# A change to a kernel

A Trainium2 kernel in raw Bass. Each change is traced through the code before it is run; then its result is given, and at the end why.

## The inputs

From the reference program:

~~~python
D_MODEL = 1024
BATCH = 1
SEQ = 512
DEPTH = 2
N_MIXERS = 2
EPS = 1e-6
POOL_WINDOWS = (2, 4, 8, 16)
N_POOL_GROUPS = len(POOL_WINDOWS)
POOL_GROUP_DIM = D_MODEL // N_POOL_GROUPS
HEAD_DIM = 64
N_HEADS = D_MODEL // HEAD_DIM
D_ATTN = N_HEADS * HEAD_DIM
ATTN_PATTERNS = ((128, 1), (512, 4), (2048, 16))
N_ATTN_GROUPS = len(ATTN_PATTERNS)
HEAD_GROUPS = tuple(N_HEADS // N_ATTN_GROUPS + (1 if g < N_HEADS % N_ATTN_GROUPS else 0) for g in range(N_ATTN_GROUPS))
ROPE_THETA = 10000.0
D_FF = -(-8 * D_MODEL // (3 * 256)) * 256
N_POOL_LAYERS = (DEPTH + 1) // 2
N_ATTN_LAYERS = DEPTH // 2
NEG_INF = -1e30
MIX_WIDTH = D_MODEL
SGU_CHUNK = 128
SGU_WIDTH = MIX_WIDTH // 2
SGU_GROUPS = 4
SGU_GROUP_DIM = SGU_WIDTH // SGU_GROUPS
ATT_WIDTH = MIX_WIDTH - SGU_WIDTH
ATT_HEAD_DIM = 64
ATT_HEADS = ATT_WIDTH // ATT_HEAD_DIM
IDX_HEADS = 4
IDX_HEAD_DIM = 64
TOPK_MAX = 256
ROPE_THETA_2 = 500000.0
ROPE_FRACTION = 4
D_FF_2 = 2816
Q_BLOCK = 128
RMS_EPS = 1e-6
def setup_inputs(seed=0):
    out = dict(first_inputs(seed))
    for name, value in second_inputs(seed + 1).items():
        if name != "x":
            out[name + "_2"] = value
    return out
def setup_inputs(seed=0):
    import zlib
    import numpy as np
    out = dict(_drawn_inputs(seed))
    spreads = {}
    factors = {'ada_b_2': 3.999,
     'norm_ffn1_2': 8.0,
     'norm_mix_2': 6.584,
     'sgu_b_2': 8.0,
     'norm_ffn2_2': 8.0,
     'final_norm_2': 2.73}
    for name, (base, spread) in spreads.items():
        noise = np.random.default_rng([zlib.crc32(name.encode()), seed]).standard_normal(out[name].shape)
        drawn = base * np.exp(spread * noise) if base else spread * noise
        out[name] = __import__('jax').numpy.asarray(drawn.astype(out[name].dtype))
    for name, factor in factors.items():
        out[name] = (out[name] * factor).astype(out[name].dtype)
    return out
~~~

## The kernel

This version passes the check below. Parts that the changes do not touch are left out, as marked.

~~~python
from contextlib import ExitStack
import numpy as np
import concourse.bass as bass
from concourse import mybir
P = 128
S = 512
D = 1024
KC = D // P
NB = S // P
DFF = 2816
NF = DFF // P
HD = 64
EPS = 1e-6
NEG = -1e30
TAKEN = -3e38
# ... lines 16 to 22 stand in the diff
ACT = mybir.ActivationFunctionType
# ... lines 24 to 30 left out
N_MOD = 9
OFF_U, OFF_VA, OFF_Q, OFF_K, OFF_V, OFF_IQ, OFF_IK, OFF_IW = 0, 512, 1024, 1536, 2048, 2560, 2816, 2880
VEC_ROWS = {}
# ... lines 34 to 36 left out
    VEC_ROWS[_name] = _at
    _at += _n
N_VEC = _at
# ... lines 40 to 42 left out
    ident = np.eye(P, dtype=np.float32)
# ... lines 44 to 62 left out
    bias = [np.where(rule, 0.0, NEG).astype(np.float32) for rule in rules]
# ... lines 64 to 69 left out
    small = np.zeros((P, 67), np.float32)
# ... lines 71 to 89 left out
def program(nc, x, norm_mix, norm_ffn, norm_final, pool_w_in, pool_w_group, pool_scale, pool_w_out,
# ... lines 91 to 93 left out
    with ExitStack() as ctx:
# ... lines 95 to 97 left out
        def place(name, shape, dt=F32, at=None):
            size = int(np.prod(shape[1:])) * 4
            if at is None:
                at = cursor[0]
                cursor[0] += (size + 31) // 32 * 32
                assert cursor[0] <= arena_at + 212480, (name, cursor[0] - arena_at)
            return nc.alloc_sbuf_tensor_at(name, shape, dt, offset=at)
        xT = place("xT", [P, KC, S])
# ... lines 106 to 110 left out
        ada_at = cursor[0]
        ada_w = place("ada_w", [P, 2, 4, 512])
        ada_acc = place("ada_acc", [P, 512])
# ... lines 114 to 121 stand in the diff
        sd_turned = place("sd_turned", [P, 2, NB])
        work_at = cursor[0]
        work = place("work", [P, 4, S])
        vec = place("vec", [P, N_VEC])
        adab = place("adab", [P, 2 * N_MOD * KC])
        mod = place("mod", [P, 2 * N_MOD * KC])
        coefs = place("coefs", [P, 2, 5, KC])
        squares = place("squares", [P, 4, P])
        small = place("small", [P, 67])
        ones = place("ones", [P, 1])
        cact = place("cact", [P, KC])
        scratch1 = place("scratch1", [P, 1])
        ada_cols = place("ada_cols", [P, S // 32])
        reg = arena_at + (cursor[0] - arena_at + 1023) // 1024 * 1024
        REG_END = reg + 2 * NF * S * 4
        assert REG_END <= arena_at + 212480, REG_END - arena_at
        ident, upper = squares[:, 0, :], squares[:, 3, :]
        quarter_sum = squares[:, 1, :]
        ada_turned = place("ada_turned", [P, S // 32, 32], at=sq_at)
        rstd_all = sumsq
# ... lines 142 to 190 left out
            ("m8", [P, 3, 8], F32)])
# ... lines 192 to 199 stand in the diff
        s_const = sem("consts_loaded")
# ... lines 201 to 207 left out
        s_x = sem("x_chunk_ready")
        s_sq = sem("square_ready")
        s_sum = sem("square_added")
        s_mean = sem("mean_ready")
        s_sd = sem("deviation_ready")
        s_rstd = sem("rstd_diagonal_ready")
        s_spread = sem("rstd_on_all_partitions")
# ... lines 215 to 217 left out
        s_actT = sem("tile_out_by_act")
# ... lines 219 to 221 left out
        s_alo = sem("act_lo_ready")
# ... lines 223 to 250 left out
        s_wT = sem("sgu_w_ready")
        s_idxmm = sem("index_scores_mm")
        s_relu = sem("index_relu_ready")
# ... lines 254 to 270 left out
        s_aw = sem("alpha_exponent_ready")
# ... lines 272 to 278 stand in the diff
        s_up = sem("up_scaled_by_rstd")
        s_wide = sem("rstd_in_sbuf")
        s_sumT = sem("head_sums_turned")
        s_sumA = sem("head_sums_in_token_order")
# ... lines 283 to 288 stand in the diff
            v = kview(w)
# ... lines 290 to 312 left out
        H0 = {name: 8 * i for i, name in enumerate(
            ["n0", "n1", "n2", "attn0", "n3", "n5", "n6", "attn1", "n7", "n8", "n9", "attn2", "n10"])}
# ... lines 315 to 324 stand in the diff
        for h in range(HEAD_GROUPS[0][1]):
# ... lines 326 to 333 left out
        DILATED = HEAD_GROUPS[0][1]
# ... lines 335 to 345 left out
        AT0, DT0, a, d = {}, {}, 0, 0
# ... lines 347 to 361 left out
        def _(sp):
# ... lines 363 to 390 left out
            for layer in range(2):
# ... lines 392 to 399 left out
                dst = raw[:, nk % RAW, :].rearrange("p (k c) -> p k c", c=P)
                ikw = kview(w)[:, :, OFF_IK:OFF_IK + HD]
                sp.dma_start(dst[:, :, 0:HD], ikw).then_inc(s_load[nk % RAW], 16)
                sp.dma_start(dst[:, :, HD:HD + IDX_HEADS], kview(w)[:, :, OFF_IW:OFF_IW + IDX_HEADS]).then_inc(s_ik2, 16)
                sp.dma_start(dst[:, :, HD + IDX_HEADS:P], ikw[:, :, IDX_HEADS:HD]).then_inc(s_ik2, 16)
# ... lines 405 to 407 left out
                for j, src in enumerate(rest):
                    load(nb + 3 + j, src, shape=256)
                by_pair = pairs_of(mix_w_out_2[layer], 0, 4)
# ... lines 411 to 417 stand in the diff
        @block.gpsimd
        def _(pool):
# ... lines 420 to 468 left out
            ada_loads(3)
# ... lines 470 to 475 stand in the diff
            steps = [0]
            def link(ins):
                steps[0] += 1
                ins.then_inc(s_act, 1)
                act.wait_ge(s_act, steps[0])
            def split_hi(nb, i=0):
# ... lines 482 to 487 left out
                if nb >= SPL:
# ... lines 489 to 504 stand in the diff
                nc.scalar.activation(h_hi[:, k, :], xT[:, k, :], ACT.Identity, scale=vec[:, r:r + 1]).then_inc(s_hhi, 1)
            def deviation(q):
                act.wait_ge(s_mean, q + 1)
# ... lines 508 to 521 stand in the diff
                    if shift is None:
                        nc.scalar.activation(h_hi[:, k, :], work[:, k % 4, :], ACT.Copy).then_inc(s_hhi, 1)
                    else:
                        if k == 0:
                            act.wait_ge(s_mod, 18 if shift < 72 else 36)
                        nc.scalar.activation(h_hi[:, k, :], work[:, k % 4, :], ACT.Identity,
                                             bias=mod[:, shift + k:shift + k + 1]).then_inc(s_hhi, 1)
# ... lines 529 to 534 stand in the diff
                nb, at, dt, aa = N0[f"ffn{f}"], AT0[f"ffn{f}"], DT0[f"ffn{f}"], ACT0[f]
                def body(i, first=False):
                    split_hi(nb + 2, i)
                    split_hi(nb + 3, i)
                    if first:
                        deviation(2 * f + 1)
                    for c in range(2):
                        if f < 2:
                            act.wait_ge(s_gate, NF * f + c + 1 + 2 * i)
                            nc.scalar.activation(work[:, c, :], work[:, c, :], ACT.Silu).then_inc(s_actT, 1)
                        else:
                            act.wait_ge(s_used, nb + 2 + 4 * i)
                            nc.scalar.activation(work[:, c, :], bank[c][:], ACT.Silu).then_inc(s_actT, 1)
                    split_hi(nb + 4, i)
                    split_hi(nb + 5, i)
                    for c in range(2):
                        act.wait_ge(s_dveT, dt + c + 1 + 2 * i)
                        nc.scalar.activation(act_hi[:, bass.ds(i * 2 + c, 1), :], work[:, 2 + c:3 + c, :], ACT.Copy).then_inc(s_ahi, 1)
                if f < 2:
                    body(0, True)
                with act.Fori(1 if f < 2 else 0, NF // 2) as i:
                    body(i)
                for s in range(22):
                    if s < 21:
                        split_hi(nb + 44 + s + 2)
                    if f in (2, 4) and s in (17, 19):
# ... lines 561 to 568 stand in the diff
                residual_squares(q_next, (7,))
            def out_phase(name, q_next):
                nb = N0[name]
                for j in range(4):
                    split_hi(nb + 2 * j + 2)
                    split_hi(nb + 2 * j + 3)
# ... lines 575 to 580 stand in the diff
                        split_hi(nb + 6 + j)
                    residual_squares(q_next, (2 * j, 2 * j + 1))
# ... lines 583 to 654 left out
            def mix(m):
# ... lines 656 to 659 left out
                def probs_hi(u):
# ... lines 661 to 664 left out
                    dst = b_["PTh"][:, h % 2, :].rearrange("p (n q) -> p n q", q=P)[:, b:b + 3 * b + 1:3, :]
                    nc.scalar.activation(dst, bank[2 + u % 2][:, 0:(b + 1) * P].rearrange("p (n q) -> p n q", q=P), ACT.Copy)\
                        .then_inc(s_pth, 1)
                def o_out(h):
                    act.wait_ge(s_pv, h0 + h + 1)
                    rows = slice(HD * (h % 2), HD * (h % 2) + HD)
                    nc.scalar.activation(b_["oT"][rows, h // 2, :], bank[4][0:HD, :], ACT.Copy).then_inc(s_o, 1)
                for u in range(nu):
                    n = (u % 4 + 1) * P
# ... lines 674 to 680 stand in the diff
# ... lines 681 to 765 left out
            residual_squares(0, range(8))
            act.wait_ge(s_setup, 1)
# ... lines 768 to 773 stand in the diff
                for n, c in enumerate((6 - 2 * j, 7 - 2 * j)):
                    act.wait_ge(s_win, 2 * j + n + 1)
                    nc.scalar.activation(p_hi[:, c, :], pP[:, n, :], ACT.Copy).then_inc(s_phi, 1)
# ... lines 777 to 786 left out
            for j in range(2):
                split_hi(nb + j + 2)
                for c in range(4 - 4 * j, 8 - 4 * j):
                    act.wait_ge(s_used, nb + j + 1)
                    r = VEC_ROWS["pool_scale"] + c
                    nc.scalar.activation(act_hi[:, c ^ 4, :], bank[c][:], ACT.Identity, scale=vec[:, r:r + 1]).then_inc(s_ahi, 1)
            out_phase("pool_out", 1)
            ffn(0, 2)
            project(0, A1_GROUPS, a1)
# ... lines 796 to 804 stand in the diff
                norm_tail(q + 1, ["n6", "n9"][l], 72 * l + 24)
                project(1 + l, A2_GROUPS[:-1], a2)
# ... lines 807 to 816 stand in the diff
            V = nc.vector
            def link(ins):
                steps[0] += 1
                ins.then_inc(s_dve, 1)
                dve.wait_ge(s_dve, steps[0])
            def split_lo(nb, i=0):
# ... lines 823 to 825 left out
                V.tensor_tensor(w_lo[:, nb % SPL, :], raw[:, nb % RAW, :], w_hi[:, nb % SPL, :].bitcast(F32),
                                ALU.subtract).then_inc(s_lo, 1)
# ... lines 828 to 866 stand in the diff
                        if k >= 4:
                            dve.wait_ge(s_hlo, base + k - 3)
                        V.scalar_tensor_tensor(out=work[:, k % 4, :], in0=xT[:, k, :], scalar=gains[:, k:k + 1],
                                               in1=rstd[:], op0=ALU.mult, op1=ALU.mult).then_inc(s_htmp, 1)
                    if k:
                        c = k - 1
                        dve.wait_ge(s_hhi, base + c + 1)
                        sh = 0.0 if shift is None else mod[:, shift + c:shift + c + 1]
                        V.scalar_tensor_tensor(out=h_lo[:, c, :], in0=work[:, c % 4, :], scalar=sh,
                                               in1=h_hi[:, c, :].bitcast(F32), op0=ALU.add, op1=ALU.subtract)\
                            .then_inc(s_hlo, 1)
# ... lines 878 to 880 left out
            def ffn(f, q_next, gate):
# ... lines 882 to 895 left out
                def body(i, ada, first=False):
                    split_lo(nb + 2, i)
                    if ada:
# ... lines 899 to 905 stand in the diff
                    if f < 2:
                        for c in range(2):
                            dve.wait_ge(s_used, nb + 2 + 4 * i)
                            V.tensor_tensor(work[:, c, :], bank[c][:], rstd_all[:], ALU.mult).then_inc(s_gate, 1)
# ... lines 910 to 950 left out
                else:
                    with dve.Fori(0, NF // 2) as i:
# ... lines 953 to 958 stand in the diff
# ... lines 959 to 962 left out
                for s in range(22):
# ... lines 964 to 967 left out
                    if 11 <= s < 15:
# ... lines 969 to 985 stand in the diff
                add_square(q_next, 7)
            def modulation_gains(l):
                m = 72 * l
# ... lines 989 to 996 stand in the diff
# ... lines 997 to 1033 left out
            def project(m, groups, bufs):
# ... lines 1035 to 1076 left out
                def take_rotated(g, tiles, first):
                    for c, (kind, idx) in enumerate(tiles):
# ... lines 1079 to 1084 left out
                        dve.wait_ge(s_actT, AT0[f"proj{m}"] + first + c + 1)
# ... lines 1086 to 1088 left out
                        if i >= 2:
# ... lines 1090 to 1096 stand in the diff
                        w = bufs["score"][:, TRI[b]:TRI[b + 1]]
                        dve.wait_ge(s_relu, y + 1)
# ... lines 1099 to 1106 left out
                for g, (slabs, tiles) in enumerate(groups):
                    for j in range(slabs):
# ... lines 1109 to 1111 left out
                        if not m or not POOL_LO[0] <= n + 2 + j - nb < POOL_LO[1]:
                            if m and n + 2 + j == nb + POOL_LO[1]:
# ... lines 1114 to 1120 stand in the diff
                                ins = V.tensor_tensor(bufs["cos"][:, table, :], bufs["cos"][:, table, :], bank[6][:], ALU.mult)
                            link(ins)
# ... lines 1123 to 1129 left out
                    posts([t for t in pending if t[0] != "u"])
# ... lines 1131 to 1137 stand in the diff
                posts([t for t in pending if t[0] != "u"])
                if m:
                    for b in range(1, NB):
                        V.tensor_scalar(bufs["masks"][:, 0, TRI[b]:TRI[b + 1]], bufs["score"][:, TRI[b]:TRI[b + 1]],
                                        -2e38, NEG, ALU.is_gt, ALU.mult).then_inc(s_mask, 1)
# ... lines 1143 to 1165 left out
            def sgu_lo(m, g):
                dve.wait_ge(s_hhi, H0[f"attn{m}"] + g + 1)
                V.tensor_tensor(h_lo[:, g, :], work[:, 2 + g % 2, :], h_hi[:, g, :].bitcast(F32), ALU.subtract).then_inc(s_hlo, 1)
            def mix(m, gate):
# ... lines 1170 to 1172 left out
                def mask_scores(u):
# ... lines 1174 to 1180 stand in the diff
                def probs_lo(u):
                    h, b = u // 4, u % 4
                    dve.wait_ge(s_pth, u0 + u + 1)
                    hi = bufs["PTh"][:, h % 2, :].rearrange("p (n q) -> p n q", q=P)[:, b:b + 3 * b + 1:3, :]
                    lo = bufs[f"PTl{h % 2}"][:].rearrange("p (n q) -> p n q", q=P)[:, b:b + 3 * b + 1:3, :]
                    V.tensor_tensor(lo, bank[2 + u % 2][:, 0:(b + 1) * P].rearrange("p (n q) -> p n q", q=P),
                                    hi.bitcast(F32), ALU.subtract).then_inc(s_pt, 1)
# ... lines 1188 to 1250 left out
            def dilated_attention():
# ... lines 1252 to 1305 left out
                for g, (lo, hi) in enumerate(HEAD_GROUPS):
                    last = V.tensor_tensor(F[:, 5, :, lo:hi], F[:, 5, :, lo:hi],
# ... lines 1308 to 1340 left out
            def gain(name, l=0):
                r = VEC_ROWS[name] + 8 * l
                return vec[:, r:r + 8]
# ... lines 1344 to 1373 left out
            for j in range(2):
                split_lo(nb + j + 2)
                for n, c in enumerate(range(4 - 4 * j, 8 - 4 * j)):
                    dve.wait_ge(s_ahi, 4 * j + n + 1)
                    r = VEC_ROWS["pool_scale"] + c
                    V.scalar_tensor_tensor(out=act_lo[:, c ^ 4, :], in0=bank[c][:], scalar=vec[:, r:r + 1],
                                           in1=act_hi[:, c ^ 4, :].bitcast(F32), op0=ALU.mult, op1=ALU.subtract).then_inc(s_alo, 1)
            out_phase("pool_out", 1, None)
            ffn(0, 2, None)
            project(0, A1_GROUPS, a1)
# ... lines 1384 to 1392 stand in the diff
                ffn(2 + 2 * l, q + 1, coefs[:, l, 3, :])
                norm_tail(q + 1, ["n6", "n9"][l], coefs[:, l, 1, :], 72 * l + 24)
                project(1 + l, A2_GROUPS[:-1], a2)
# ... lines 1396 to 1410 stand in the diff
            def mm3(dst, wh, wl, mh, ml, first, last):
                T.matmul(dst, wh, mh, start=first, stop=False)
                T.matmul(dst, wh, ml, start=False, stop=False)
                return T.matmul(dst, wl, mh, start=False, stop=last)
# ... lines 1415 to 1420 left out
            def half_pair(nb, half, banks, mh, ml, ready=None, i=0, midway=None):
# ... lines 1422 to 1426 left out
                for c, j in order:
# ... lines 1428 to 1432 left out
                    ins = mm3(bank[banks[c]][:], hi[:, j, c * P:(c + 1) * P], lo[:, j, c * P:(c + 1) * P],
                              mh[:, k, :], ml[:, k, :], k == 0, k == KC - 1)
                ins.then_inc(s_used, 1)
            def keep_warm(n):
# ... lines 1437 to 1466 stand in the diff
                    if not first:
                        pe.wait_ge(s_actT, at + 2 * i)
                    q = 2 * f + 1
                    if first and f < 2:
                        pe.wait_ge(s_x, 8 * q + 6)
# ... lines 1472 to 1495 left out
                def down(half, kk, i=0, loop=False, signal=False):
# ... lines 1497 to 1501 left out
                    for c in range(4):
                        for j in range(2):
# ... lines 1504 to 1508 left out
                            dst = bank[(4 if half == 0 else 0) + c][:].rearrange("p (o s) -> p o s", o=1)
# ... lines 1510 to 1514 left out
                for half in range(2):
                    down(half, 0)
# ... lines 1517 to 1522 stand in the diff
                nb, dt = N0[name], DT0[name]
                for s, v in free:
                    pe.wait_ge(s, v)
                for j in range(4):
                    if j >= 2:
                        pe.wait_ge(s_x, free_x[name] + 2 * (j - 1))
                    first = OUT_BANK[name] + 2 * (j % 2)
                    pair(nb + 2 * j, (first, first + 1), mh, ml, ready if j == 0 else None)
            free_x = {"pool_out": 8, "out0": 24, "out1": 56, "out2": 80}
            def project(m, groups, bufs, hname):
# ... lines 1533 to 1558 left out
                def index_scores(x0):
                    for x in (x0, x0 + 1):
                        y, b, h = 12 * (m - 1) + x, x // 4 + 1, x % 4
# ... lines 1562 to 1568 stand in the diff
                        q, k = slice(b * P, (b + 1) * P), slice(0, (b + 1) * P)
                        mm3(bank[6 + x % 2][:, k], bufs["iqTh"][r, h // 2, q], bufs["iqTl"][r, h // 2, q],
                            bufs["ikTh"][r, 0, k], bufs["ikTl"][r, 0, k], True, True).then_inc(s_idxmm, 1)
                for g, (slabs, tiles) in enumerate(groups):
                    if g >= 2:
                        pe.wait_ge(s_actT, at + counts[g - 2])
# ... lines 1575 to 1588 left out
                    else:
                        hi, lo = slab(n, P)
                        pe.wait_ge(s_lo, n + 1)
                        for k in range(KC):
                            ins = mm3(bank[2 * (g % 2)][:], hi[:, k, :], lo[:, k, :], h_hi[:, k, :], h_lo[:, k, :],
                                      k == 0, k == KC - 1)
# ... lines 1595 to 1602 stand in the diff
# ... lines 1603 to 1613 left out
            def mix(m):
                t = ATT[m]
# ... lines 1616 to 1629 stand in the diff
# ... lines 1630 to 1658 left out
                def first_part(step):
# ... lines 1660 to 1671 left out
                    if step % 8 == 3:
# ... lines 1673 to 1681 stand in the diff
# ... lines 1682 to 1832 left out
            ffn(0, "n1")
            project(0, A1_GROUPS, a1, "n2")
# ... lines 1835 to 1841 stand in the diff
                ffn(2 + 2 * l, ["n5", "n8"][l])
                mean(q + 1)
                project(1 + l, A2_GROUPS[:-1], a2, ["n6", "n9"][l])
                mix(1 + l)
# ... lines 1846 to 1862 stand in the diff
        'mix_w_out_2', 'norm_ffn2_2', 'ffn2_w_in_2', 'ffn2_w_out_2', 'final_norm_2']
_CONSTS = ['squares', 'rope', 'masks', 'small']
# ... lines 1865 to 1880 left out
~~~

## The check

Each version is built for the chip and then run in the instruction-level simulator with its race detector on. The run must end, and the outputs must be finite and agree with the reference within bounds. A version can fail by a data race, a semaphore race, a deadlock, NaN or inf, wrong values, a read of memory that it has not written, or a refusal by the build. The simulator fills memory that was never written with NaN and refuses most reads of bytes that still belong to an earlier tile.

## Change 1, to the kernel above

~~~diff
--- before.py
+++ after.py
@@ -16,7 +16,7 @@
 SLAB = 1024
 RAW = 4
 SPL = 2
-POOL_LO = (6, 23)
+POOL_LO = (10, 23)
 F32 = mybir.dt.float32
 FR = mybir.dt.float32r
 I32 = mybir.dt.int32
@@ -114,8 +114,6 @@
         sumsq = place("sumsq", [P, S])
         sq_at = cursor[0]
         sq = place("sq", [P, 2, S])
-        diag_hi = place("diag_hi", [P, NB, P], FR, at=sq_at)
-        diag_lo = place("diag_lo", [P, NB, P], FR, at=sq_at + S * 4)
         turn_hi = place("turn_hi", [P, 2, P], FR)
         ones_r = place("ones_r", [P, P], FR)
         sd4 = place("sd4", [P, 4, NB])
@@ -192,8 +190,9 @@
         a2["vNl"] = place("a2_vNl", [P, NB, 4 * P], FR, at=reg + 20 * S * 4)
         a2["PTl1"] = place("a2_probsT_lo1", [P, PT_BLOCKS * P], FR, at=SCORE_AT)
         assert PT_BLOCKS * P * 4 <= TRI[NB] * 6
-        yT = place("yT", [P, KC, S], at=reg)
-        y_nat = place("y_nat", [P, NB, D], at=reg + KC * S * 4)
+        y_nat = place("y_nat", [P, NB, D], at=ada_at)
+        final_gain = work[:, 0:2, :].rearrange("p n s -> p (n s)")
+        token_sums = ada_cols
         bank = [ctx.enter_context(nc.psum_tensor(f"bank{i}", [P, S], F32)) for i in range(8)]
         def sem(name):
             return ctx.enter_context(nc.semaphore(name))
@@ -272,7 +271,6 @@
         s_ae = sem("alpha_exp_done")
         s_on = sem("o_scaled")
         s_otr = sem("coef_spread")
-        s_ytr = sem("y_transposed")
         s_ynat = sem("y_natural_ready")
         s_out = [sem(f"out_block{b}_stored") for b in range(NB)]
         s_gate = sem("gate_scaled_by_rstd")
@@ -283,6 +281,13 @@
         s_sumB = sem("head_sums_back")
         s_even = sem("even_chunk_of_a_slab_done")
         s_part = sem("first_part_added_to_x")
+        s_ratio = sem("second_mean_over_first_variance")
+        s_first = sem("first_half_of_x_turned")
+        s_second = sem("second_half_of_x_turned")
+        s_gain = sem("final_gain_loaded")
+        s_wgt = sem("first_half_of_x_gained")
+        s_ssq = sem("token_sum_of_squares_by_act")
+        s_ynat2 = sem("y_first_half_scaled_by_act")
         def kview(w):
             return w.rearrange("(k p) c -> p k c", p=P)
         def pairs_of(w, col0, n_pairs):
@@ -315,10 +320,17 @@
         HT0 = {name: 8 * i for i, name in enumerate(["n0", "n5", "n6", "n7", "n8", "n9", "n10"])}
         SCALED_AFTER = {1: "n1", 2: "n2", 3: "n3"}
         GAIN_ROW = {1: VEC_ROWS["norm_ffn"], 2: VEC_ROWS["norm_mix"] + KC, 3: VEC_ROWS["norm_ffn"] + KC}
-        LATE = {4: "ffn2", 6: "proj1", 7: "ffn3", 8: "ffn4", 9: "proj2", 10: "ffn5"}
+        LATE = {5: "ffn2", 6: "proj1", 7: "ffn3", 8: "ffn4", 9: "proj2", 10: "ffn5"}
+        def nth(q):
+            return q + 1 if q < 4 else q
+        def sq_count(q, k):
+            return 32 + 2 * k + q - 3 if q in (4, 5) else 8 * q + k + 1
+        def sum_count(q, k):
+            return 28 + 2 * (k - 1) + q - 3 if q in (4, 5) else 7 * q + k
         OT0 = [0, 9, 14]
         OUT_BANK = {"pool_out": 4, "out0": 0, "out1": 0, "out2": 0}
         SCORE_BANKS = (0, 1, 6)
+        MIX_BANKS = (6, 0, 1)
         V0 = [0, 8, 12]
         ACT0 = {"pool": 0} | {f: 8 + NF * f for f in range(6)}
         A0 = []
@@ -411,7 +423,8 @@
                 load_list(f"out{1 + layer}", by_pair[0::2] + by_pair[1::2], 256)
                 load_ffn(3 + 2 * layer)
             for b in range(NB):
-                sp.wait_ge(s_ynat, 2 * b + 2)
+                sp.wait_ge(s_ynat, b + 1)
+                sp.wait_ge(s_ynat2, b + 1)
                 sp.dma_start(out[0, b * P:(b + 1) * P, :], y_nat[:, b, :]).then_inc(s_out[b], 16)
             for b in range(NB):
                 sp.wait_ge(s_out[b], 16)
@@ -470,6 +483,8 @@
             positions(2)
             mix_tables(2)
             project_lo(2)
+            pool.wait_ge(s_alo, ACT0[5] + NF)
+            pool.dma_start(final_gain, final_norm_2[None, :].to_broadcast([P, D])).then_inc(s_gain, 16)
         PHASE_LD = [64, 64 + 64, 64 + 128]
         @block.scalar
         def _(act):
@@ -489,16 +504,24 @@
                     act.wait_ge(s_used, nb - SPL + 1 + 4 * i)
                 nc.scalar.activation(w_hi[:, nb % SPL, :], raw[:, nb % RAW, :], ACT.Copy).then_inc(s_hi, 1)
             def square_chunk(q, k):
-                act.wait_ge(s_x, 8 * q + k + 1)
-                n = 7 * q + k
+                if q == 5:
+                    total, part, size = work[:, 0, :], work[:, 1 + (k - 1) % 2, :], gain_col("norm_final", k)
+                else:
+                    act.wait_ge(s_x, 8 * q + k + 1)
+                    total, part, size = sumsq[:], sq[:, (k - 1) % 2, :], 1.0
                 if k == 0:
-                    if q:
-                        act.wait_ge(s_sd, q)
-                    nc.scalar.activation(sumsq[:], xT[:, 0, :], ACT.Square).then_inc(s_sq, 1)
+                    if q and q != 5:
+                        act.wait_ge(s_sd, nth(q - 1))
+                    if q == 5:
+                        act.wait_ge(s_alo, ACT0[1] + NF)
+                    nc.scalar.activation(total, xT[:, 0, :], ACT.Square, scale=size).then_inc(s_sq, 1)
                 else:
-                    if n - 1 >= 2:
-                        act.wait_ge(s_sum, n - 2)
-                    nc.scalar.activation(sq[:, (n - 1) % 2, :], xT[:, k, :], ACT.Square).then_inc(s_sq, 1)
+                    if k >= 3:
+                        act.wait_ge(s_sum, sum_count(q, k - 2))
+                    nc.scalar.activation(part, xT[:, k, :], ACT.Square, scale=size).then_inc(s_sq, 1)
+            def gain_col(name, k):
+                r = VEC_ROWS[name] + k
+                return vec[:, r:r + 1]
             def gained_hi(q, k):
                 act.wait_ge(s_x, 8 * q + k + 1)
                 r = GAIN_ROW[q] + k
@@ -508,14 +531,18 @@
                 if q == 2:
                     nc.scalar.activation(sd_turned[:, 0, :], bank[7][:, NB:2 * NB], ACT.Sqrt, bias=small[:, 65:66])
                 nc.scalar.activation(sd4[:, 0, :], bank[7][:, 0:NB], ACT.Sqrt, bias=small[:, 65:66]).then_inc(s_sd, 1)
+            def root_table():
+                nc.scalar.activation(scratch1[:], small[:, 65:66], ACT.Sqrt)
             def norm_tail(q, hname, shift):
-                nc.scalar.activation(scratch1[:], small[:, 65:66], ACT.Sqrt)
-                act.wait_ge(s_mean, q + 1)
-                nc.scalar.activation(sd4[:, 0, :], bank[7][:, 0:NB], ACT.Sqrt, bias=small[:, 65:66]).then_inc(s_sd, 1)
+                if q == 5:
+                    act.wait_ge(s_ratio, 1)
+                    nc.scalar.activation(sd4[:, 0, :], sd4[:, 3, :], ACT.Sqrt, bias=small[:, 65:66])
+                    nc.scalar.activation(sd4[:, 2, :], sd4[:, 1, :], ACT.Sqrt).then_inc(s_sd, 1)
+                else:
+                    act.wait_ge(s_mean, nth(q))
+                    nc.scalar.activation(sd4[:, 0, :], bank[7][:, 0:NB], ACT.Sqrt, bias=small[:, 65:66]).then_inc(s_sd, 1)
                 if q in LATE:
                     split_hi(N0[LATE[q]] + 1)
-                if hname is None:
-                    return
                 base = H0[hname]
                 for k in range(KC):
                     act.wait_ge(s_htmp, HT0[hname] + k + 1)
@@ -529,6 +556,8 @@
             def residual_squares(q, ks):
                 for k in ks:
                     square_chunk(q, k)
+                    if q == 4:
+                        square_chunk(5, k)
                     if q in SCALED_AFTER:
                         gained_hi(q, k)
             def ffn(f, q_next):
@@ -561,8 +590,12 @@
                         j = (s - 17) // 2
                         act.wait_ge(s_tab, f - 2 + j + 1)
                         nc.scalar.activation(side["cos"][:, j, :], side["cos"][:, j, :], ACT.Sin).then_inc(s_sin, 1)
-                    if 12 <= s < 16:
+                    if 12 <= s < 16 and q_next is not None:
                         residual_squares(q_next, (s - 12,))
+                if q_next is None:
+                    return
+                if q_next not in SCALED_AFTER:
+                    root_table()
                 residual_squares(q_next, (4, 5, 6))
                 if q_next in SCALED_AFTER:
                     split_hi(nb + 67)
@@ -575,6 +608,7 @@
                     residual_squares(q_next, (2 * j, 2 * j + 1))
             def out_rest(name, q_next):
                 nb = N0[name]
+                root_table()
                 split_hi(nb + 5)
                 for j in range(4):
                     if j < 3:
@@ -674,7 +708,7 @@
                     act.wait_ge(s_masked, u0 + u + 1)
                     if u >= 2:
                         act.wait_ge(s_tr, u0 + u - 1)
-                    nc.scalar.activation(b_["P"][:, u % 2, 0:n], bank[SCORE_BANKS[u % 3]][:, 0:n], ACT.Exp, scale=-1.0,
+                    nc.scalar.activation(b_["P"][:, u % 2, 0:n], bank[MIX_BANKS[u % 3]][:, 0:n], ACT.Exp, scale=-1.0,
                                          bias=b_["nmx"][:, u:u + 1], accum_out=b_["den"][:, u:u + 1]).then_inc(s_exp, 1)
                     if u:
                         probs_hi(u - 1)
@@ -768,6 +802,7 @@
             link(nc.scalar.activation(vec[:], bank[4][:, 0:N_VEC], ACT.Copy))
             nc.scalar.activation(adab[:], bank[5][:, 0:2 * N_MOD * KC], ACT.Copy)
             nc.scalar.activation(cact[:], vec[:, VEC_ROWS["c"]:VEC_ROWS["c"] + KC], ACT.Silu).then_inc(s_vec, 1)
+            root_table()
             norm_tail(0, "n0", None)
             nb = N0["pool_in"]
             def pool_hi(j):
@@ -796,9 +831,9 @@
             dilated_attention()
             out_phase("out0", 3)
             ffn(1, 4)
-            norm_tail(4, None, None)
-            residual_squares(5, range(8))
             norm_tail(5, "n5", 0)
+            act.wait_ge(s_spread, 6)
+            nc.scalar.activation(rstd_all[:], bank[7][:], ACT.Copy).then_inc(s_wide, 1)
             for l in range(2):
                 q = 5 + 3 * l
                 ffn(2 + 2 * l, q + 1)
@@ -807,10 +842,26 @@
                 mix(1 + l)
                 out_rest(f"out{1 + l}", q + 2)
                 norm_tail(q + 2, ["n7", "n10"][l], 72 * l + 48)
-                ffn(3 + 2 * l, q + 3)
+                ffn(3 + 2 * l, q + 3 if l == 0 else None)
                 if l == 0:
                     norm_tail(8, "n8", 72)
-            norm_tail(11, None, None)
+            def token_squares(b, at):
+                nc.scalar.activation(sq[:, b % 2, :], bank[4 + b][:], ACT.Square, accum_out=token_sums[:, at + b:at + b + 1])\
+                    .then_inc(s_ssq, 1)
+            root_table()
+            for b in range(NB):
+                act.wait_ge(s_first, b + 1)
+                token_squares(b, 0)
+            for b in range(NB - 1):
+                act.wait_ge(s_second, b + 1)
+                token_squares(b, NB)
+            act.wait_ge(s_ratio, 2)
+            nc.scalar.activation(sd4[:, 0, :], token_sums[:, 2 * NB:3 * NB], ACT.Sqrt, bias=small[:, 65:66], scale=1.0 / D)\
+                .then_inc(s_sd, 1)
+            act.wait_ge(s_rstd, nth(11))
+            act.wait_ge(s_wgt, NB)
+            for b in range(NB):
+                nc.scalar.activation(y_nat[:, b, 0:S], y_nat[:, b, 0:S], ACT.Identity, scale=sd4[:, 1, b:b + 1]).then_inc(s_ynat2, 1)
         @block.vector
         def _(dve):
             steps = [0]
@@ -828,39 +879,43 @@
             def add_square(q, k):
                 if k == 0:
                     return
-                dve.wait_ge(s_sq, 8 * q + k + 1)
+                dve.wait_ge(s_sq, sq_count(q, k))
                 if k > 1:
-                    dve.wait_ge(s_sum, 7 * q + k - 1)
-                V.tensor_tensor(sumsq[:], sumsq[:], sq[:, (7 * q + k - 1) % 2, :], ALU.add).then_inc(s_sum, 1)
-            def rstd_diagonals(q):
-                inv, hi, lo = sd4[:, 1, :], sd4[:, 2, :], sd4[:, 3, :]
-                eye = ident.unsqueeze(1).to_broadcast([P, NB, P])
-                dve.wait_ge(s_sd, q + 1)
-                link(V.reciprocal(inv, sd4[:, 0, :]))
+                    dve.wait_ge(s_sum, sum_count(q, k - 1))
+                if q == 5:
+                    total, part = work[:, 0, :], work[:, 1 + (k - 1) % 2, :]
+                else:
+                    total, part = sumsq[:], sq[:, (k - 1) % 2, :]
+                V.tensor_tensor(total, total, part, ALU.add).then_inc(s_sum, 1)
+                if q == 4:
+                    add_square(5, k)
+            def rstd_columns(q):
+                inv = sd4[:, 1, :]
+                if q == 5:
+                    first = sd4[:, 3, :]
+                    dve.wait_ge(s_mean, nth(q))
+                    link(V.tensor_scalar(first, bank[7][:, 0:NB], EPS, None, ALU.add))
+                    link(V.reciprocal(inv, first))
+                    V.tensor_tensor(first, bank[7][:, NB:2 * NB], inv, ALU.mult).then_inc(s_ratio, 1)
+                    dve.wait_ge(s_sd, nth(q))
+                    link(V.reciprocal(inv, sd4[:, 0, :]))
+                    V.tensor_tensor(inv, inv, sd4[:, 2, :], ALU.mult).then_inc(s_rstd, 1)
+                    return
+                dve.wait_ge(s_sd, nth(q))
                 if q == 2:
                     V.reciprocal(sd_turned[:, 1, :], sd_turned[:, 0, :])
-                link(V.tensor_copy(hi.bitcast(FR), inv))
-                V.tensor_tensor(lo, inv, hi, ALU.subtract)
-                V.tensor_tensor(diag_hi[:], eye, hi.unsqueeze(2).to_broadcast([P, NB, P]), ALU.mult).then_inc(s_rstd, 1)
-                dve.wait_ge(s_rstd, 2 * q + 1)
-                V.tensor_tensor(diag_lo[:], eye, lo.unsqueeze(2).to_broadcast([P, NB, P]), ALU.mult).then_inc(s_rstd, 1)
+                V.reciprocal(inv, sd4[:, 0, :]).then_inc(s_rstd, 1)
             def gained_lo(q, k):
                 r = GAIN_ROW[q] + k
                 dve.wait_ge(s_hhi, H0[SCALED_AFTER[q]] + k + 1)
                 V.scalar_tensor_tensor(out=h_lo[:, k, :], in0=xT[:, k, :], scalar=vec[:, r:r + 1],
                                        in1=h_hi[:, k, :].bitcast(F32), op0=ALU.mult, op1=ALU.subtract).then_inc(s_hlo, 1)
             def norm_tail(q, hname, gains, shift=None):
-                rstd_diagonals(q)
+                rstd_columns(q)
                 if q in LATE:
                     split_lo(N0[LATE[q]] + 1)
-                dve.wait_ge(s_spread, q + 1)
+                dve.wait_ge(s_spread, 5 if q == 5 else q + 1)
                 rstd = bank[6]
-                if hname is None:
-                    dst = xT if q == 4 else yT
-                    for k in range(KC):
-                        V.scalar_tensor_tensor(out=dst[:, k, :], in0=xT[:, k, :], scalar=gains[:, k:k + 1], in1=rstd[:],
-                                               op0=ALU.mult, op1=ALU.mult).then_inc(s_x, 1)
-                    return
                 base, ht = H0[hname], HT0[hname]
                 for k in range(KC + 1):
                     if k < KC:
@@ -899,7 +954,7 @@
                         ada_half(i, 0)
                     split_lo(nb + 3, i)
                     if first:
-                        rstd_diagonals(2 * f + 1)
+                        rstd_columns(2 * f + 1)
                         dve.wait_ge(s_spread, 2 * f + 2)
                         V.tensor_copy(rstd_all[:], bank[6][:]).then_inc(s_wide, 1)
                         dve.wait_ge(s_wide, f + 1)
@@ -953,6 +1008,11 @@
                         body(i, False)
                 if f == 1:
                     modulation_gains(0)
+                if f == 2:
+                    dve.wait_ge(s_wide, 3)
+                    for k in range(KC):
+                        V.scalar_tensor_tensor(out=xT[:, k, :], in0=xT[:, k, :], scalar=gain("norm_final")[:, k:k + 1],
+                                               in1=rstd_all[:], op0=ALU.mult, op1=ALU.mult).then_inc(s_x, 1)
                 if f == 3:
                     modulation_gains(1)
                 def down_done(half, c):
@@ -969,17 +1029,24 @@
                         c = s - 11
                         down_done(0, c)
                         residual(c, bank[4 + c][:], gate)
-                    if 12 <= s < 16:
+                    if 12 <= s < 16 and q_next is not None:
                         add_square(q_next, s - 12)
                         if q_next in SCALED_AFTER:
                             gained_lo(q_next, s - 12)
+                if q_next is None:
+                    dve.wait_ge(s_gain, 16)
+                    for b in range(NB):
+                        dve.wait_ge(s_first, b + 1)
+                        V.tensor_tensor(y_nat[:, b, 0:S], bank[4 + b][:], final_gain[:, 0:S], ALU.mult).then_inc(s_wgt, 1)
                 for c in range(4, 8):
                     down_done(1, c - 4)
                     residual(c, bank[c - 4][:], gate)
-                    if c > 4:
+                    if c > 4 and q_next is not None:
                         if q_next in SCALED_AFTER:
                             gained_lo(q_next, c - 1)
                         add_square(q_next, c - 1)
+                if q_next is None:
+                    return
                 if q_next in SCALED_AFTER:
                     split_lo(nb + 67)
                     gained_lo(q_next, 7)
@@ -989,8 +1056,11 @@
                 dve.wait_ge(s_mod, 18 * (l + 1))
                 for n, (vecname, sc) in enumerate((("f1", 8), ("mix2", 32), ("f2", 56))):
                     r = VEC_ROWS[vecname] + 8 * l
-                    V.scalar_tensor_tensor(out=coefs[:, l, n, :], in0=mod[:, m + sc:m + sc + 8], scalar=1.0,
-                                           in1=vec[:, r:r + 8], op0=ALU.add, op1=ALU.mult)
+                    ins = V.scalar_tensor_tensor(out=coefs[:, l, n, :], in0=mod[:, m + sc:m + sc + 8], scalar=1.0,
+                                                 in1=vec[:, r:r + 8], op0=ALU.add, op1=ALU.mult)
+                    if l == 0 and n == 0:
+                        link(ins)
+                        V.tensor_tensor(coefs[:, 0, 0, :], coefs[:, 0, 0, :], gain("norm_final"), ALU.mult)
                 V.tensor_scalar(coefs[:, l, 3, :], mod[:, m + 16:m + 24], 0.5, None, ALU.mult)
                 link(V.tensor_scalar(coefs[:, l, 4, :], mod[:, m + 64:m + 72], 0.5, None, ALU.mult))
             def out_phase(name, q_next, gate):
@@ -1090,7 +1160,7 @@
                             dve.wait_ge(s_post, PO0[m] + i - 1)
                         V.tensor_tensor(bufs["rot"][:, i % 2, :], src, bufs["cos"][:, 0, :], ALU.mult).then_inc(s_dveT2, 1)
                 staged, taken, rotated, first = [0], [0], [0], 0
-                ROUNDS = {9: 1, 10: 1, 11: 1, 12: 1, 13: 2, 14: 1, 15: 2, 16: 1, 17: 2, 18: 1, 19: 2, 20: 1}
+                ROUNDS = {9: 1, 11: 1, 12: 1, 13: 1, 14: 2, 15: 2, 16: 2, 17: 2, 18: 1, 19: 2, 20: 1}
                 def index_sums(x0):
                     for x in (x0, x0 + 1):
                         y, b, h = 12 * (m - 1) + x, x // 4 + 1, x % 4
@@ -1114,7 +1184,7 @@
                                 dve.wait_ge(s_lo, n + 2 + j)
                             split_lo(n + 2 + j)
                         if m == 0 and slot == 0:
-                            rstd_diagonals(2)
+                            rstd_columns(2)
                         if m == 0 and slot == 1:
                             dve.wait_ge(s_spread, 3)
                             for table in range(2):
@@ -1131,7 +1201,7 @@
                     take_rotated(g, tiles, first)
                     first += len(tiles)
                     pending = tiles
-                    if m and g == 2:
+                    if m and g == 7:
                         dve.wait_ge(s_wtr, m)
                         V.tensor_tensor(bufs["wT"][:], bank[7][:].rearrange("p (g t) -> p g t", t=P),
                                         upper.unsqueeze(1).to_broadcast([P, 4, P]), ALU.mult).then_inc(s_wT, 1)
@@ -1174,7 +1244,7 @@
                     b = u % 4
                     n = (b + 1) * P
                     dve.wait_ge(s_scmm, u0 + u + 1)
-                    scores = bank[SCORE_BANKS[u % 3]][:, 0:n]
+                    scores = bank[MIX_BANKS[u % 3]][:, 0:n]
                     V.tensor_tensor_reduce(out=scores, in0=scores,
                                            in1=bufs["masks"][:, 0, TRI[b]:TRI[b + 1]], scale=-(HD ** -0.5), scalar=3e38,
                                            op0=ALU.add, op1=ALU.min, accum_out=bufs["nmx"][:, u:u + 1]).then_inc(s_masked, 1)
@@ -1384,9 +1454,6 @@
             dilated_attention()
             out_phase("out0", 3, None)
             ffn(1, 4, None)
-            norm_tail(4, None, gain("norm_final"))
-            for k in range(1, KC):
-                add_square(5, k)
             norm_tail(5, "n5", coefs[:, 0, 0, :], 0)
             for l in range(2):
                 q = 5 + 3 * l
@@ -1396,15 +1463,22 @@
                 mix(1 + l, mod[:, 72 * l + 40:72 * l + 48])
                 out_rest(f"out{1 + l}", q + 2, mod[:, 72 * l + 40:72 * l + 48])
                 norm_tail(q + 2, ["n7", "n10"][l], coefs[:, l, 2, :], 72 * l + 48)
-                ffn(3 + 2 * l, q + 3, coefs[:, l, 4, :])
+                ffn(3 + 2 * l, q + 3 if l == 0 else None, coefs[:, l, 4, :])
                 if l == 0:
                     norm_tail(8, "n8", coefs[:, 1, 0, :], 72)
-            norm_tail(11, None, gain("final2"))
+            b = NB - 1
+            dve.wait_ge(s_second, NB)
+            link(V.tensor_copy(work[:, 3, :], bank[4 + b][:]))
+            link(V.tensor_tensor_reduce(out=work[:, 2, :], in0=bank[4 + b][:], in1=work[:, 3, :], scale=1.0, scalar=0.0,
+                                        op0=ALU.mult, op1=ALU.add, accum_out=token_sums[:, NB + b:NB + b + 1]))
+            dve.wait_ge(s_ssq, NB + 3)
+            V.tensor_tensor(token_sums[:, 2 * NB:3 * NB], token_sums[:, 0:NB], token_sums[:, NB:2 * NB], ALU.add).then_inc(s_ratio, 1)
+            dve.wait_ge(s_sd, nth(11))
+            V.reciprocal(sd4[:, 1, :], sd4[:, 0, :]).then_inc(s_rstd, 1)
+            dve.wait_ge(s_rstd, nth(11))
             for b in range(NB):
-                for half in range(2):
-                    n = 2 * b + half
-                    dve.wait_ge(s_ytr, n + 1)
-                    V.tensor_copy(y_nat[:, b, 512 * half:512 * half + 512], bank[n % 4][:]).then_inc(s_ynat, 1)
+                V.scalar_tensor_tensor(out=y_nat[:, b, S:D], in0=bank[4 + b][:], scalar=sd4[:, 1, b:b + 1], in1=final_gain[:, S:D],
+                                       op0=ALU.mult, op1=ALU.mult).then_inc(s_ynat, 1)
         @block.tensor
         def _(pe):
             T = nc.tensor
@@ -1437,30 +1511,39 @@
                 for _ in range(n):
                     T.matmul(bank[4][:, 0:2 * P], ones_r[:], turn_hi[:].rearrange("p n c -> p (n c)"), start=True, stop=True)
             def square_sums(q):
-                pe.wait_ge(s_sum, 7 * q + 7)
+                pe.wait_ge(s_sum, sum_count(q, 7))
                 if q == 2:
                     for r in range(4):
                         T.matmul(bank[7][:, NB + r:NB + r + 1], sumsq[:, r::4], ones[:, 0:1], start=True, stop=True)
                 for b in range(NB):
                     ins = T.matmul(bank[7][:, b:b + 1], sumsq[:, b * P:(b + 1) * P], ones[:, 0:1], start=True, stop=True)
+                if q == 4:
+                    pe.wait_ge(s_sum, sum_count(5, 7))
+                    for b in range(NB):
+                        ins = T.matmul(bank[7][:, NB + b:NB + b + 1], work[:, 0, b * P:(b + 1) * P], ones[:, 0:1],
+                                       start=True, stop=True)
                 ins.then_inc(s_mean, 1)
+            def spread_columns(dst, cols):
+                for b in range(NB):
+                    ins = T.transpose(dst[:, b * P:(b + 1) * P], cols[:, b:b + 1].to_broadcast([P, P]), ident)
+                ins.then_inc(s_spread, 1)
             def spread(q):
-                for n, d in enumerate((diag_hi, diag_lo)):
-                    pe.wait_ge(s_rstd, 2 * q + n + 1)
-                    ins = T.matmul(bank[6][:], ones_r[:], d[:].rearrange("p b t -> p (b t)"), start=n == 0, stop=n == 1)
-                ins.then_inc(s_spread, 1)
+                pe.wait_ge(s_rstd, nth(q))
+                spread_columns(bank[6], sd4[:, 1, :])
+                if q == 5:
+                    spread_columns(bank[7], sd4[:, 2, :])
             def mean(q):
                 if q == 0:
                     pe.wait_ge(s_ones, 3)
                 else:
-                    pe.wait_ge(s_x, 8 * q + 4)
+                    pe.wait_ge(s_x, 8 * (4 if q == 5 else q) + 4)
                     keep_warm(9)
-                square_sums(q)
+                square_sums(4 if q == 5 else q)
                 if q:
                     keep_warm(6)
                 spread(q)
                 if q and q < 11:
-                    keep_warm(48 if q == 4 else 10)
+                    keep_warm(10)
             def ffn(f, hname):
                 nb, at, dt, aa = N0[f"ffn{f}"], AT0[f"ffn{f}"], DT0[f"ffn{f}"], ACT0[f]
                 def body(i, ada, first=False):
@@ -1517,6 +1600,12 @@
                     with pe.Fori(0, 4) as i:
                         down(half, 1, i, True)
                         down(half, 2, i, True)
+                    if f == 5 and half == 1:
+                        pe.wait_ge(s_x, 8 * 11 + 4)
+                        for b in range(NB):
+                            for c in range(4):
+                                ins = T.transpose(bank[4 + b][:, c * P:(c + 1) * P], xT[:, c, b * P:(b + 1) * P], ident)
+                            ins.then_inc(s_first, 1)
                     down(half, 9)
                     down(half, 10, signal=True)
             def out_phase(name, mh, ml, ready, free):
@@ -1562,7 +1651,6 @@
                         if x == 0:
                             pe.wait_ge(s_post, PO0[m] + 3)
                             pe.wait_ge(s_wi, m)
-                            pe.wait_ge(s_wT, m)
                         if x >= 2:
                             pe.wait_ge(s_relu, y - 1)
                         r = slice(HD * (h % 2), HD * (h % 2) + HD)
@@ -1595,8 +1683,9 @@
                         ins.then_inc(s_used, 1)
                     n += slabs
                     posts(pending)
-                    if m and g == 1:
+                    if m and g == 7:
                         pe.wait_ge(s_phaseld, PHASE_LD[m])
+                        pe.wait_ge(s_relu, 12 * m)
                         for w in range(4):
                             ins = T.transpose(bank[7][:, w * P:(w + 1) * P], bufs["sguw"][:, w, :], ident)
                         ins.then_inc(s_wtr, 1)
@@ -1616,14 +1705,13 @@
                 u0, bufs, nu, nh = t["u0"], a2, t["nu"], t["nh"]
                 nb, out = N0[f"proj{m}"] + 21, N0[f"out{m}"]
                 pe.wait_ge(s_post, PO0[m] + 19)
-                pe.wait_ge(s_actT, AT0[f"out{m}"] - 2)
                 def scores(u):
                     h, b = u // 4, u % 4
                     if u >= 3:
                         pe.wait_ge(s_exp, u0 + u - 2)
                     r = slice(HD * (h % 2), HD * (h % 2) + HD)
                     q, k = slice(b * P, (b + 1) * P), slice(0, (b + 1) * P)
-                    mm3(bank[SCORE_BANKS[u % 3]][:, k], bufs["qTh"][r, h // 2, q], bufs["qTl"][r, h // 2, q],
+                    mm3(bank[MIX_BANKS[u % 3]][:, k], bufs["qTh"][r, h // 2, q], bufs["qTl"][r, h // 2, q],
                         bufs["kTh"][r, h // 2, k], bufs["kTl"][r, h // 2, k], True, True).then_inc(s_scmm, 1)
                 def values(h):
                     c = h // 2
@@ -1673,9 +1761,10 @@
                         ins.then_inc(s_even, 1)
                     if step % 8 == 7:
                         ins.then_inc(s_used, 1)
+                pe.wait_ge(s_relu, 12 * m)
                 scores(0)
+                pe.wait_ge(s_actT, AT0[f"out{m}"] - 2)
                 scores(1)
-                pe.wait_ge(s_relu, 12 * m)
                 scores(2)
                 for u in range(nu):
                     if u in FILL:
@@ -1835,7 +1924,6 @@
             dilated_attention()
             out_phase("out0", a1["out_hi"], a1["out_lo"], (s_hlo, H0["attn0"]), [(s_pt, ATT[1]["u0"]), (s_exp, ATT[1]["u0"])])
             ffn(1, "n3")
-            mean(4)
             mean(5)
             for l in range(2):
                 q = 5 + 3 * l
@@ -1846,17 +1934,16 @@
                 out_rest(1 + l)
                 mean(q + 2)
                 ffn(3 + 2 * l, ["n7", "n10"][l])
-                mean(q + 3)
-            for b in range(NB):
-                for half in range(2):
-                    n = 2 * b + half
-                    if n == 0:
-                        pe.wait_ge(s_x, 8 * 13)
-                    if n >= 4:
-                        pe.wait_ge(s_ynat, n - 3)
-                    for k in range(4):
-                        ins = T.transpose(bank[n % 4][:, k * P:(k + 1) * P], yT[:, 4 * half + k, b * P:(b + 1) * P], ident)
-                    ins.then_inc(s_ytr, 1)
+                if l == 0:
+                    mean(8)
+            pe.wait_ge(s_wgt, NB)
+            pe.wait_ge(s_ssq, NB)
+            for c in range(4, 8):
+                pe.wait_ge(s_x, 8 * 11 + c + 1)
+                for b in range(NB):
+                    ins = T.transpose(bank[4 + b][:, (c - 4) * P:(c - 3) * P], xT[:, c, b * P:(b + 1) * P], ident)
+                    if c == 7:
+                        ins.then_inc(s_second, 1)
 _INS = ['x', 'norm_mix', 'norm_ffn', 'norm_final', 'pool_w_in', 'pool_w_group', 'pool_scale', 'pool_w_out',
         'attn_w_qkv', 'attn_w_out', 'ffn_w_gate', 'ffn_w_up', 'ffn_w_down', 'c_2', 'positions_2', 'ada_w_2',
         'ada_b_2', 'norm_ffn1_2', 'ffn1_w_in_2', 'ffn1_w_out_2', 'norm_mix_2', 'mix_w_in_2', 'sgu_w_2', 'sgu_b_2',
~~~

### Trace

1. The diff, in order:
   - `POOL_LO` goes (6,23) to (10,23). `diag_hi`/`diag_lo` and `yT` go. `y_nat` moves to `ada_at`. `final_gain` views `work[:,0:2]` and `token_sums` views `ada_cols`.
   - `s_ytr` goes and seven semaphores come. `LATE`, `nth`, `sq_count`, `sum_count` and `MIX_BANKS` change or appear.
   - SP waits `s_ynat` and `s_ynat2`. Pool loads `final_gain`.
   - ACT: squares for q=4 and q=5 are interleaved, the q=5 tail is new, `rstd_all` is copied from bank 7, and the final token squares are new.
   - DVE: `rstd_columns`, xT scaling in `ffn(2)`, a changed coefficient, `ROUNDS`, and a later `wT`.
   - PE: broadcast transposes replace the diagonals, the `s_relu` and `s_actT` waits move, and x is transposed into banks 4..7.

2. Space. `ada_w` takes 2\*4\*512\*4 = 16384 bytes per partition and `y_nat` takes 4\*1024\*4 = 16384, so it fits exactly. `token_sums` uses columns 0..11 of 16. The last printed adaLN gains come at f=3, and `y_nat` is first written at f=5.

3. Do the square counts stay continuous? `sq_count(3,7)`=32; q=4 gives 33,35..47; q=5 gives 34,36..48; q=6 starts at 49. `sum_count(3,7)`=28; q=4 gives 29..41, q=5 gives 30..42, and q=6 k=1 gives 43. ACT issues 4 then 5 for each k, and DVE adds in the same order through the nested `add_square(5,k)`. Every number is hit once.

4. Are `sq` and `work` reused too early? `part` alternates by (k-1)%2. At k=3 ACT waits 29 or 30, the add of k=1. At k=1 and 2 there is no wait, but k=0 passed `s_sd` of the previous norm. That follows PE's `s_mean`, which follows the last `s_sum`. For q=5, k=0 waits `s_alo` 8+22+22 = 52, the end of `ffn(1)`'s use of `work`. Closed by those waits.

5. `s_mean`, `s_sd` and `s_rstd` each count 4 for q=0..3, then 5 for q=5 and q for q≥6. `nth` gives 4, 5, 6 and at the end 11. `s_spread` goes 1..4, then 5 and 6 in q=5, and 7=q+1 for q=6. They agree.

6. q=5 arithmetic. Bank 7 columns 0..3 hold mean(x²) and 4..7 hold mean((g x)²). DVE forms v+EPS, its reciprocal and the ratio (`s_ratio` 1). ACT forms sqrt(ratio+EPS) in `sd4[0]` and the first rstd in `sd4[2]`. DVE multiplies 1/`sd4[0]` by `sd4[2]`. `coefs[:,0,0,:]` gains the factor `norm_final`, with a `link` before the in-place multiply. The product is the two norms chained.

7. `spread_columns` transposes `cols[:, b:b+1].to_broadcast([P,P])`, all fp32, so out[m,p]=cols[p]. The Trainium skill's PSUM page says an fp32 transpose writes the input dtype uncast. The four pieces stay in one bank. Bank 7 is rewritten only after `s_rstd` 5, which follows both DVE reads of it.

8. Who orders `rstd_all`? ACT waits `s_spread` 6, copies bank 7, and makes `s_wide` 3. DVE waits 3 after the `ffn(2)` body and scales eight chunks, so `s_x` goes 41..48 and the residual starts at 49. Does residual(0) read xT[0] unsynchronised on the same engine? Before it come down slabs whose `s_lo` follows the scaling, and PE waits for those before signalling the half. That chain orders it. PE's later write of bank 7 follows ACT splits queued behind the copy.

9. Project and mix. The first mix score now goes to bank 6 after `s_relu` 12m; the next two go to banks 0 and 1 after the `s_actT` wait that guarded them before. ACT and DVE both use `MIX_BANKS`. Bank 7 receives the SGU transposes at g=7 after `s_relu` 12m. Could that wait precede the last `index_scores`? The call sites are left out. `ROUNDS` starts at slot 9 and already needs the index scores, which suggests they precede g=7, so no cycle shows. The removed PE wait on `s_wT` is covered later: DVE's mask work follows `wT`, ACT's exp follows the mask, and PE waits `s_exp`.

10. Final half one. Pool waits `s_alo` 8+110+22=140, so `work[0:2]` is free, and sets `s_gain` 16. In `ffn(5)`, PE waits `s_x` 92, which means banks 4..7 have been read by the residual, then transposes xT 0..3 there. Half 1 keeps accumulating in banks 0..3, which the transposes' bit clearing does not reach. DVE reaches residual 3 at s=14, before the splits PE still needs, so there is no deadlock.

11. ACT's `token_squares(b,0)` and DVE's `V.tensor_tensor(y_nat[:, b, 0:S], bank[4 + b][:]...` both start on `s_first` b+1. Is this a fault? Both only read the bank, so no value depends on their order. The Trainium skill's PSUM page does say that ScalarE and VectorE reads of one bank × quadrant at once raise a collision on the chip. Nothing separates them here. As a memory race, read against read has no conflicting write. Whether the check's detector counts it is not settled by the code, so it stays the main risk.

12. Final half two. PE waits `s_wgt` 4 and `s_ssq` 4, both readers of each bank, then `s_x` 93..96. ACT squares banks 4..6 (`s_ssq` 7) while DVE copies bank 7 to `work[3]` under a `link` and reduces with one PSUM input. `work[0:2]` is untouched. DVE waits 7=NB+3, and `s_ratio` 2, `s_sd` 11 and `s_rstd` 11 follow. DVE writes `y_nat[:,b,S:D]` and ACT scales `[0:S]`; SP waits b+1 on both. Every byte stored is written first.

13. Skipped waits with `q_next=None`: the early returns on ACT and DVE drop only squares, a table touch and splits for `SCALED_AFTER`. The `ffn(5)` slabs are all split by the end of the 22-step loop.

14. Weighing: counts, aliases and values agree throughout. The riskiest new access is the shared read of banks 4..7 in step 11; its writes are closed by `s_first` before and `s_wgt`/`s_ssq` after, and only the read-read overlap stays open. The left-out index placement is a smaller risk. The forecast is a pass, with a bank conflict as the likeliest failure.

Verdict before the run: it passes the check (chance of passing: 66 in 100).

### Result

The version failed with a data race.

~~~text
PsumBankConflict: PSUM bank conflict (core 0): DVE READ(bank4) and the earlier Activation READ(bank4) both use PSUM bank 4, partitions 0-31, and nothing orders them: the earlier instruction is Activation instruction #1443 and engine DVE is only synchronized with Activation instructions through #1441.
Prior Instruction I-3737 : ACT Activation wait:S[first_half_of_x_turned]>=1 out=[dt.float32@sq_58_set:[[1024, 128], [1, 512]], dt.float32@ada_cols_73_set:[[16, 128], [1, 1]]] in=[dt.float32@bank4_set:[[512, 128], [1, 512]], 0, 1, 0] func=ActivationFunctionType.Square  update:S[token_sum_of_squares_by_act]++1
Current Instruction I-7787 : DVE TensorTensor wait:S[first_half_of_x_turned]>=1 out=[dt.float32@y_nat_139_set:[[4096, 128], [1, 512]]] in=[dt.float32@bank4_set:[[512, 128], [1, 512]], dt.float32@work_63_set:[[2048, 128], [1, 512]]] op=AluOpType.mult  update:S[first_half_of_x_gained]++1
~~~

## Trying a fix

Step 11 left this overlap open. I-3737, the `Square` of `token_squares(0, 0)`, and I-7787, the multiply into `y_nat`, both read bank 4 after `first_half_of_x_turned` >= 1; DVE knows ACT only through #1441, not #1443. One read must wait for the other's semaphore.

~~~diff
--- before.py
+++ after.py
@@ -852,4 +852,5 @@
             for b in range(NB):
                 act.wait_ge(s_first, b + 1)
+                act.wait_ge(s_wgt, b + 1)
                 token_squares(b, 0)
             for b in range(NB - 1):
~~~

`s_wgt` b+1 marks the end of DVE's read of bank 4+b, so each first-half ACT read follows it. DVE's multiplies need no token square, and ACT has finished its `ffn(5)` splits, so no cycle arises. In the second half ACT reads banks 4 to 6 while DVE reads bank 7, and DVE returns after `s_ssq` 7. The remaining risk is a fault in the final tail or wrong values that this stop hid. Chance of passing: 85 in 100.

The patched version failed with a data race.

~~~text
RaceCondition: Single-core race (core 0)
WRITE(sq_58) without proper synchronization with prior op WRITE(sq_58) which is Activation instruction #1443, but this WRITE is only synchronized with Activation instructions through #1441.
Prior Instruction I-3738 : ACT Activation wait:S[first_half_of_x_gained]>=1 out=[dt.float32@sq_58_set:[[1024, 128], [1, 512]], dt.float32@ada_cols_73_set:[[16, 128], [1, 1]]] in=[dt.float32@bank4_set:[[512, 128], [1, 512]], 0, 1, 0] func=ActivationFunctionType.Square  update:S[token_sum_of_squares_by_act]++1
Current Instruction I-3744 : ACT Activation wait:S[first_half_of_x_gained]>=3 out=[dt.float32@sq_58_set:[[1024, 128], [1, 512]], dt.float32@ada_cols_73_set+2:[[16, 128], [1, 1]]] in=[dt.float32@bank6_set:[[512, 128], [1, 512]], 0, 1, 0] func=ActivationFunctionType.Square  update:S[token_sum_of_squares_by_act]++1
~~~

### A second try, on top of the first

The first try's cause was right and that fault is gone; another one now shows. I-3738 is `token_squares(0, 0)` and I-3744 is `token_squares(2, 0)`. Both write `sq[:, b % 2, :]`, plane 0. They run on ACT, but ACT is synchronized with its own instructions only through #1441, while the first write is #1443. `s_wgt` 3 reports only DVE's multiplies, and nothing makes ACT wait for its own `s_ssq`. The change's two-plane rotation in `token_squares` set this off. The n-th square, with n = at + b, reuses the plane of square n-2, whose end makes `s_ssq` n-1. A repair can wait for that count from n = 2 on. Placed inside the function, it also covers the second half, where squares 4, 5 and 6 need 3, 4 and 5.

~~~diff
--- before.py
+++ after.py
@@ -847,4 +847,6 @@
                     norm_tail(8, "n8", 72)
             def token_squares(b, at):
+                if at + b >= 2:
+                    act.wait_ge(s_ssq, at + b - 1)
                 nc.scalar.activation(sq[:, b % 2, :], bank[4 + b][:], ACT.Square, accum_out=token_sums[:, at + b:at + b + 1])\
                     .then_inc(s_ssq, 1)
~~~

Each reused plane of `sq` now waits for its earlier writer: counts 1 and 2 in the first half, 3 to 5 in the second. Those increments come from squares already issued, so the waits cannot deadlock. The totals 4 and 7 that PE and DVE expect stay the same. In the tail, DVE's in-engine steps use `link` and the `sd4` accesses have semaphores. Wrong values or one more unordered access there remain possible. Chance of passing: 85 in 100.

The patched version passed the check.

The pass confirms both causes: the bank conflict went with the first hunk, and the write order on `sq` with the second. The first hunk orders the two readers of each bank. The second gives the check the order it asks for: no printed line reads what these squares leave in `sq`, so that order alone changes no output. Some waits are now redundant: `s_wgt` at b + 1 already implies the older wait on `s_first`, and squares 4 and 5 are ordered through PE's wait for `s_ssq` NB. It gives up overlapped reads of one bank. The patched version was not run on a chip.

## Why change 1 failed

The rule that decides the bank conflict is on the Trainium skill's PSUM page: two engines on one bank × quadrant at once collide, reads against reads included. Before the change, DVE alone read the banks of the final transposes, and `s_ytr` ordered it after PE.

The second fault has its own rule. The check asks for a wait or an explicit drain between two writes of the same bytes when both are on ScalarE, as here. `square_chunk` had such a wait for its planes of `sq`, through `s_sum`; the new `token_squares` reused the planes without one.

A chip is exposed to the first fault as well. The same page measured ScalarE-read with VectorE-read raising `PSUM_COLLISION` (status 1004), with colliding readers mostly getting wrong data. Both the sums of squares and the first half of `y_nat` could suffer whenever the reads overlap. This kernel on a chip: not run.

The trace in hindsight. Step 11 found the exact pair and cited the rule, then set it aside: "Both only read the bank, so no value depends on their order" and "is not settled by the code". The first clause contradicts the measurement on the same page, where colliding readers return wrong values. The second is true of the check's text, which names data races and not bank conflicts, but the cited rule already made the overlap a fault, and the run shows that the detector counts it. Equal waits left the pair unordered, so step 14 should have forecast a failure from it.

Step 14's "only the read-read overlap stays open" also passed over the second fault. Step 4 checked the reuse of `sq` by `square_chunk`, but steps 11 and 12 did not ask the same of `token_squares`, whose squares come back to a plane after two. The first try's run reported it. The first try's forecast named the final tail as the risk without naming this reuse.

The new code itself hinted at the bank rule. In the second half ACT takes only `range(NB - 1)`, while DVE takes `b = NB - 1` and waits `s_ssq` for NB + 3 before it reads the other banks. The first half had no such separation; the patched version supplies one.

Recounting supports the trace's totals: 52, 140, 92, and the square and sum sequences up to 48 and 42.

To carry over. When a change lets ScalarE and VectorE both consume a PSUM bank after one producer semaphore, check that one reader waits for the other's completion. Two reads of one bank × quadrant conflict just as a read and a write do. For this check, see also that each ScalarE or VectorE rewrite of a scratch plane is ordered after its earlier write by a wait, direct or through another engine, or on the same engine by an explicit drain, even if nobody reads the data.
